# A change to a kernel

A Trainium2 kernel in raw Bass. Each change is traced through the code before it is run; then its result is given, and at the end why.

## The inputs

From the reference program:

~~~python
D_MODEL = 1024
BATCH = 1
SEQ = 512
DEPTH = 1
CHUNK = 64
EPS = 1e-6
GMLP_BLOCK = 128
GMLP_GROUPS = 4
GMLP_GROUP_DIM = 128
GMLP_WIDTH = GMLP_GROUPS * GMLP_GROUP_DIM
HG_HEADS = 8
HG_DK = 128
HG_DV = D_MODEL // HG_HEADS
HG_WIDTH = HG_HEADS * HG_DK
HG_VWIDTH = HG_HEADS * HG_DV
N_BRANCH = 2
D_FF = 4 * D_MODEL
IN_SPLITS = (GMLP_WIDTH, GMLP_WIDTH, HG_WIDTH, HG_WIDTH, HG_VWIDTH, HG_VWIDTH, D_MODEL, D_MODEL)
IN_COLS = sum(IN_SPLITS)
DEPTH_2 = 2
N_EVEN = (DEPTH_2 + 1) // 2
N_ODD = DEPTH_2 // 2
D_FF_2 = 2816
N_MOD = 9
ATT_HEADS = 4
ATT_QK_DIM = 64
ATT_V_DIM = 2 * ATT_QK_DIM
QK_COLS = ATT_HEADS * 2 * ATT_QK_DIM
ATT_WIDTH = ATT_HEADS * ATT_V_DIM
Q_BLOCK = 128
POOL_WINDOWS = (2, 4, 8, 16)
POOL_GROUPS = len(POOL_WINDOWS)
POOL_WIDTH = D_MODEL // 2
POOL_GROUP_DIM = POOL_WIDTH // POOL_GROUPS
AB_IN_WIDTH = 2 * QK_COLS + ATT_WIDTH + POOL_WIDTH
MIX_WIDTH = ATT_WIDTH + POOL_WIDTH
CONV_WIDTH = D_MODEL
CONV_K = 3
_drawn_inputs = setup_inputs
def setup_inputs(seed=0):
    out = dict(first_inputs(seed))
    for name, value in second_inputs(seed + 1).items():
        if name != "x":
            out[name + "_2"] = value
    return out
def setup_inputs(seed=0):
    import zlib
    import numpy as np
    out = dict(_drawn_inputs(seed))
    spreads = {}
    factors = {'gmlp_ln_g': 2.988,
     'gmlp_ln_b': 7.623,
     'hg_norm_g': 2.676,
     'qk_norm_g_2': 8.0,
     'lambda_q1_2': 64.0,
     'lambda_k1_2': 200.0,
     'lambda_q2_2': 4.299,
     'lambda_k2_2': 2.82,
     'subln_g_2': 2.913}
    for name, (base, spread) in spreads.items():
        noise = np.random.default_rng([zlib.crc32(name.encode()), seed]).standard_normal(out[name].shape)
        drawn = base * np.exp(spread * noise) if base else spread * noise
        out[name] = __import__('jax').numpy.asarray(drawn.astype(out[name].dtype))
    for name, factor in factors.items():
        out[name] = (out[name] * factor).astype(out[name].dtype)
    return out
~~~

## The kernel

This version passes the check below. Parts that the changes do not touch are left out, as marked.

~~~python
from contextlib import ExitStack
import concourse.bass as bass
from concourse import mybir
F32 = mybir.dt.float32
F32R = mybir.dt.float32r
I32 = mybir.dt.int32
U8 = mybir.dt.uint8
ALU = mybir.AluOpType
ACT = mybir.ActivationFunctionType
AX = mybir.AxisListType
ds = bass.ds
P = 128
EPS = 1e-6
class Steps:
    def __init__(self, sem, names, reps=1, base=0):
        self.sem, self.names, self.base, self.per = sem, list(names), base, len(names)
        assert len(set(self.names)) == self.per
        self.end = base + reps * self.per
        self.place = {n: k for k, n in enumerate(self.names)}
        self.cursor = 0
    def one(self, name):
        assert self.names[self.cursor % self.per] == name, (name, self.names[self.cursor % self.per])
        self.cursor += 1
        return 1
    def after(self, name, i=0):
        k = self.base + self.place[name] + 1
        return k + i * self.per if isinstance(i, int) else i * self.per + k
    def before(self, i=0):
        return self.base + i * self.per if isinstance(i, int) else i * self.per + self.base
# ... lines 30 to 37 left out
):
    _, S, D = x.shape
    DK = D // P
    NT = S // P
    PAN = 2 * P
    UNIT = DK * PAN
    GW = gmlp_ln_g.shape[1]
    FF = w_ff1.shape[2]
    FFG = FF // D
    FF2 = ffn_wg_2.shape[3]
    PAIRS = D // PAN
# ... lines 49 to 59 left out
    U_MIX = U_GM + 4
    U_OUT = U_MIX + 4 * PAIRS
    U_FF = U_OUT + 4
    u = U_FF + 8 * FFG
    GROUPS = []
# ... lines 65 to 68 left out
    U_FFN = {}
    U_AB = U_ABO = U_C = U_CO = 0
# ... lines 71 to 83 left out
    with ctx:
# ... lines 85 to 93 left out
        def sem(name):
            return ctx.enter_context(nc.semaphore(name))
        xT = sb("xT", [P, DK, S], F32)
        w_raw = sb("w_raw", [P, 2, UNIT], F32)
        w_hi = sb("w_hi", [P, 2, UNIT], F32R)
        w_lo = sb("w_lo", [P, 2, UNIT], F32R)
        a_hi = sb("a_hi", [P, DK, S], F32R)
        a_lo = sb("a_lo", [P, DK, S], F32R)
# ... lines 102 to 104 left out
        sq = sb("sq", [P, 2, S], F32)
        stats = sb("stats", [P, 2, S], F32)
        ssq, rstd = stats[:, 0, :], stats[:, 1, :]
        nt = sb("nt", [P, 2, S], F32)
        ev = sb("ev", [P, 2, 2 * S], F32)
        hid = sb("hid", [P, 2 * S], F32)
        ones = sb("ones", [P, P], F32)
# ... lines 112 to 121 left out
        eps_col = sb("eps_col", [P, 1], F32)
# ... lines 123 to 137 left out
        b_hi = ar("b_hi", [P, DK, S], F32R, 48)
        b_lo = ar("b_lo", [P, DK, S], F32R, 64)
# ... lines 140 to 187 left out
        po = ctx.enter_context(nc.psum_tensor("po", [P, 2, 2, S], F32))
        pm = ctx.enter_context(nc.psum_tensor("pm", [P, 4, S], F32))
        raw_landed = [sem("raw_landed0"), sem("raw_landed1")]
        hi_done = sem("weight_hi_act")
        lo_done = sem("weight_lo_dve")
        chunk_done = sem("chunk_done")
        out_taken = [sem("out_taken0"), sem("out_taken1")]
# ... lines 195 to 201 left out
        query_landed = [sem("query_landed0"), sem("query_landed1")]
        stored = [sem("stored0"), sem("stored1")]
# ... lines 204 to 209 stand in the diff
        s_m_act, s_m_dve = sem("mix_act"), sem("mix_dve")
        s_f_act, s_f_dve, s_ada = sem("ff_act"), sem("ff_dve"), sem("ada_dve")
# ... lines 212 to 214 left out
        s_w_act, s_w_dve = sem("ffn_act"), sem("ffn_dve")
        s_a_act, s_a_dve, s_a_pe = sem("at_act"), sem("at_dve"), sem("at_pe")
        s_c_act, s_c_dve = sem("cv_act"), sem("cv_dve")
        s_o_pe, s_o_dve = sem("out_pe"), sem("out_dve")
        pre_pe = Steps(s_pre_pe, ["vec", "b0", "b1"] + [f"x{k}" for k in range(DK)])
# ... lines 220 to 228 stand in the diff
            ba = norm_act[name].end
            names = [f"add{k}" for k in range(DK - 2)] + ["t0"]
            for k in range(1, DK):
                names += [f"t{k}", f"lo{k - 1}"]
            names += [f"lo{DK - 1}"]
            norm_dve[name] = Steps(s_n_dve, names, base=bd)
            bd = norm_dve[name].end
            norm_pe[name] = Steps(s_n_pe, ["sum"] + (["plain_sum"] if name == "00" else []), base=bp)
            bp = norm_pe[name].end
# ... lines 238 to 259 left out
        mix_dve = Steps(s_m_dve, ["m", "ml"], reps=PAIRS, base=1)
# ... lines 261 to 266 left out
        mods = Steps(s_mods, [f"{n}0{j}" for j in range(3) for n in ("gain", "gate")] + ["sub8", "pair"]
                     + [f"{n}1{j}" for j in range(3) for n in ("gain", "gate")])
        ffn_act, ffn_dve = {}, {}
        ba, bd = 0, 1
        for l in range(2):
            for j in range(2):
                for g, n in enumerate(GROUPS):
                    ffn_act[l, j, g] = Steps(s_w_act, ["hi"], reps=n // 2, base=ba)
                    ffn_dve[l, j, g] = Steps(s_w_dve, ["lo"], reps=n // 2, base=bd)
                    ba, bd = ffn_act[l, j, g].end, ffn_dve[l, j, g].end
# ... lines 277 to 321 left out
        cv_act = Steps(s_c_act, ["hi"], reps=PAIRS)
        cv_dve = Steps(s_c_dve, ["z"] + [f"{n}{it}{b}" for it in range(PAIRS) for n in ("y0", "y1", "y2", "lo")
                                         for b in range(2) if not (n == "lo" and b)])
# ... lines 325 to 327 left out
        def norm_cols(name):
            plain = {"mix": C_MIX, "ffn": C_FFN}
            if name in plain:
                return cols[:, plain[name]:plain[name] + DK], zero8[:, :]
            if name == "00":
                return pair_gain[:, :], mod[:, 0, 0:DK]
            l, j = int(name[0]), int(name[1])
            return mgain[:, 3 * l + j, :], mod[:, l, 3 * j * DK:(3 * j + 1) * DK]
# ... lines 336 to 340 left out
        def taken(eng, un, banks=2):
            s = un % 2
            eng.wait_ge(out_taken[s], un - s + 2 + banks)
        def wait_x(eng, name, k):
            if name == "mix":
                eng.wait_ge(s_pre_dve, pre_dve.after(f"x{k}"))
            else:
                taken(eng, x_unit[name] + k // 2, k % 2 + 1)
# ... lines 349 to 388 left out
            def square(w, u0, n=4):
                v = view(w)
                with sp.Fori(0, n // 2) as i:
                    for k in range(2):
                        load(k, at(i, 4, 2 * (u0 + k) - 2), v[:, :, ds(i * 2 * PAN + k * PAN, PAN)])
# ... lines 394 to 402 left out
            def ffn(l, j):
                vg, vu = view(ffn_wg_2[l, j]), view(ffn_wu_2[l, j])
                r0 = 0
                for g, n in enumerate(GROUPS):
                    u0 = U_FFN[l, j, g]
                    with sp.Fori(0, n // 2) as i:
                        load(0, at(i, 4, 2 * u0 - 2), vg[:, :, ds(i * PAN + r0, PAN)])
                        load(1, at(i, 4, 2 * u0), vu[:, :, ds(i * PAN + r0, PAN)])
                    square(ffn_wd_2[l, j, r0:r0 + n * P, :], u0 + n)
                    r0 += n * P
# ... lines 413 to 498 left out
        def _(pe):
            def product(slot, un, kc, hi, lo, wait_k=None, ks=None, between=None, wait_hi=None):
# ... lines 501 to 520 left out
                ks = ks or list(range(kc))
# ... lines 522 to 524 left out
                for k, b in order:
# ... lines 526 to 532 left out
                    wh = w_hi[:, slot, k * PAN + b * P:k * PAN + (b + 1) * P]
                    wl = w_lo[:, slot, k * PAN + b * P:k * PAN + (b + 1) * P]
# ... lines 535 to 540 left out
            def product_tokens(slot, un, wait_k=None, between=None):
                pe.wait_ge(lo_done, at(un, 2, 1))
                pe.wait_ge(out_taken[slot], at(un, 1, 2 - slot))
                o = po[:, slot, :, :].rearrange("p b (t n) -> p (b t) n", n=PAN)
                for t in range(NT):
                    if between is not None and t == NT // 2:
                        between()
                    for k in range(DK):
                        if wait_k is not None and t == 0:
                            wait_k(k)
                        if t == 0 and k == DK // 2:
                            pe.wait_ge(lo_done, at(un, 2, 2))
                        ah, al = a_hi[:, k, t * P:(t + 1) * P], a_lo[:, k, t * P:(t + 1) * P]
                        wh, wl = w_hi[:, slot, k * PAN:(k + 1) * PAN], w_lo[:, slot, k * PAN:(k + 1) * PAN]
                        pe.matmul(o[:, t, :], ah, wh, start=(k == 0), stop=False)
                        pe.matmul(o[:, t, :], ah, wl, start=False, stop=False)
# ... lines 557 to 562 stand in the diff
                for k in (DK - 2, DK - 1):
                    pe.wait_ge(s_n_act, norm_act[name].after(f"sq{k}"))
                    gains = sum_gain[:, k - (DK - 2), :] if name == "00" else ones[:, :]
                    mm = pe.matmul(pm[:, 0, :], gains, sq[:, k % 2, :], start=False, stop=(k == DK - 1))
                mm.then_inc(s_n_pe, norm_pe[name].one("sum"))
                if name == "00":
                    pe.wait_ge(s_fin_dve, fin_dve.after(f"p{DK - 1}"))
                    pe.matmul(pm[:, 1, :], ones[:, :], plain_ssq, start=True, stop=True)\
                        .then_inc(s_n_pe, norm_pe[name].one("plain_sum"))
            def normed(name):
                return lambda k: pe.wait_ge(norm_dve[name].sem, norm_dve[name].after(f"lo{k}"))
            def normed_hi(name):
                return lambda k: pe.wait_ge(s_n_act, norm_act[name].after(f"hi{k}"))
# ... lines 576 to 593 left out
            def sixteenth(slot, un, tokens, j):
# ... lines 595 to 597 left out
                if tokens:
                    o = po[:, slot, :, :].rearrange("p b (t n) -> p (b t) n", n=PAN)
                    t = j // 4
                    for k in range(2 * (j % 4), 2 * (j % 4) + 2):
                        ah, al = a_hi[:, k, t * P:(t + 1) * P], a_lo[:, k, t * P:(t + 1) * P]
                        wh, wl = w_hi[:, slot, k * PAN:(k + 1) * PAN], w_lo[:, slot, k * PAN:(k + 1) * PAN]
# ... lines 604 to 606 left out
                else:
                    b, k = divmod(j, DK)
                    wh = w_hi[:, slot, k * PAN + b * P:k * PAN + (b + 1) * P]
                    wl = w_lo[:, slot, k * PAN + b * P:k * PAN + (b + 1) * P]
# ... lines 611 to 620 left out
            def pair(p, tokens):
# ... lines 622 to 627 left out
                for n, v in enumerate([LV] + list(range(LV))):
# ... lines 629 to 636 left out
                    for t in range(2 * NT):
                        if v == LV:
                            ks, qs = kk[:, t * P:(t + 1) * P], qq[:, t * P:(t + 1) * P]
                        else:
                            ks, qs = kl[:, v % 2, t * P:(t + 1) * P], ql[:, v % 2, t * P // 2:(t + 1) * P // 2]
# ... lines 642 to 686 left out
            def branches(i, first=False):
                u0 = i * 4 + U_MIX
                if not first:
                    product(0, u0, DK, a_hi, a_lo)
                product(1, u0 + 1, GW // P, d_hi, d_lo,
                        lambda k: pe.wait_ge(s_g_dve, gm_dve.after(f"dl{k}")))
                product(0, u0 + 2, DK, a_hi, a_lo)
                product(1, u0 + 3, DK, c_hi, c_lo)
# ... lines 695 to 706 stand in the diff
                for r in range(4):
                    mm = pe.matmul(pm[:, 3, 0:AC], quarter_cols[:, r, :],
                                   ada_red[:, :].rearrange("p (j r) -> p j r", r=4)[:, :, r],
                                   start=(r == 0), stop=(r == 3))
# ... lines 711 to 719 stand in the diff
                    if v == 2:
                        modulation(g)
            hidden_group(0, first=True)
            with pe.Fori(1, FFG) as g:
# ... lines 724 to 743 stand in the diff
                    mm = pe.matmul(pm[:, 2 + b, :], half_ones[:, :], ev[:, v % 2, b * S:(b + 1) * S],
                                   start=True, stop=True)
# ... lines 746 to 775 left out
            def heads_step(un, j):
# ... lines 777 to 781 left out
                wh = w_hi[:, s, k * PAN + b * P:k * PAN + (b + 1) * P]
                wl = w_lo[:, s, k * PAN + b * P:k * PAN + (b + 1) * P]
# ... lines 784 to 788 left out
            def values_step(un, j):
# ... lines 790 to 795 left out
                for k in range(2 * (j % 4), 2 * (j % 4) + 2):
                    ah, al = a_hi[:, k, t * P:(t + 1) * P], a_lo[:, k, t * P:(t + 1) * P]
                    wh, wl = w_hi[:, s, k * PAN:(k + 1) * PAN], w_lo[:, s, k * PAN:(k + 1) * PAN]
# ... lines 799 to 804 left out
            def mixed_step(j):
# ... lines 806 to 812 left out
                wh = w_hi[:, s, k * PAN + b * P:k * PAN + (b + 1) * P]
                wl = w_lo[:, s, k * PAN + b * P:k * PAN + (b + 1) * P]
# ... lines 815 to 817 left out
                if j >= 14:
                    mm.then_inc(chunk_done, 1)
# ... lines 820 to 831 left out
                head_sum(1)
                scores(0)
# ... lines 834 to 842 stand in the diff
            product_tokens(0, U_AB + 4, between=second_sum_and_scores)
            pe.wait_ge(at_landed, 5 * 16)
            taken(pe, U_AB + 3)
# ... lines 846 to 880 left out
            output_sum(3)
# ... lines 882 to 896 stand in the diff
                taken(pe, U_END - 2)
                if t >= 2:
                    pe.wait_ge(s_o_dve, out_dve.after(f"c{t - 2}"))
                for k in range(DK):
                    mm = pe.transpose(pm[:, 2 * (t % 2) + k // 4, (k % 4) * P:(k % 4 + 1) * P],
                                      xT[:, k, t * P:(t + 1) * P], ident[:, :])
                mm.then_inc(s_o_pe, out_pe.one(f"t{t}"))
        @block.scalar
        def _(act):
            def done(un):
                act.wait_ge(chunk_done, at(un, 2, 2))
            def weight_hi(un, halves=(0, 1), s=0):
                for h in halves:
                    part = slice(h * UNIT // 2, (h + 1) * UNIT // 2)
                    if h == 0:
                        act.wait_ge(raw_landed[s], at(un - s, 8, 16))
                        if not (isinstance(un, int) and un < 2):
                            act.wait_ge(chunk_done, at(un, 2, -2))
# ... lines 915 to 921 stand in the diff
                    if u0 is not None and k in (0, 2, 4):
                        weight_hi(u0 + 2 + k // 2, s=(k // 2) % 2)
                    wait_x(act, name, k)
                    if k >= 2:
                        act.wait_ge(nd.sem, nd.after(f"add{k - 2}"))
                        if name == "00":
                            act.wait_ge(s_fin_dve, fin_dve.after(f"p{k - 2}"))
                    act.activation(sq[:, k % 2, :], xT[:, k, :], ACT.Square).then_inc(s_n_act, na.one(f"sq{k}"))
                if name == "mix":
                    weight_hi(0, s=0)
                act.wait_ge(s_n_pe, norm_pe[name].after("sum"))
                floor = eps2_col if name == "00" else eps_col
                act.activation(rstd[:, :], pm[:, 0, :], ACT.Ln, bias=floor[:, :], scale=1.0 / D)\
                    .then_inc(s_n_act, na.one("ln"))
                act.wait_ge(s_n_act, na.after("ln"))
                act.activation(rstd[:, :], rstd[:, :], ACT.Exp, scale=-0.5).then_inc(s_n_act, na.one("rstd"))
                shift = norm_cols(name)[1]
# ... lines 939 to 1159 left out
            def ffn(l, j, before):
                norm(f"{l}{2 * j}", before)
                for g, n in enumerate(GROUPS):
                    with act.Fori(0, n // 2) as i:
                        un = i * 2 + U_FFN[l, j, g]
                        done(un)
                        act.activation(ev[:, 0, :], po[:, 0, :, :].rearrange("p b n -> p (b n)"), ACT.Silu)\
                            .then_inc(out_taken[0], 2)
                        weight_hi(un + 2, s=0)
                        weight_hi(un + 3, (0,), s=1)
                        act.wait_ge(out_taken[1], un + 4)
                        act.activation(b_hi[:, ds(i * 2, 2), :].rearrange("p b n -> p (b n)"), hid[:, :], ACT.Copy)\
                            .then_inc(s_w_act, ffn_act[l, j, g].one("hi"))
                        weight_hi(un + 3, (1,), s=1)
                    if g + 1 < len(GROUPS):
                        for v in range(4):
                            weight_hi(U_FFN[l, j, g] + n + v + 2, s=v % 2)
                return U_FFN[l, j, len(GROUPS) - 1] + GROUPS[-1]
# ... lines 1178 to 1288 left out
            ffn_out = ffn(0, 1, U_ABO)
            ffn_out = ffn(1, 0, ffn_out)
# ... lines 1291 to 1302 left out
            ffn_out = ffn(1, 1, U_CO)
# ... lines 1304 to 1306 left out
        def _(dve):
            def done(un):
                dve.wait_ge(chunk_done, at(un, 2, 2))
            def weight_lo(un, halves=(0, 1), s=0):
                for h in halves:
                    part = slice(h * UNIT // 2, (h + 1) * UNIT // 2)
                    dve.wait_ge(hi_done, at(un, 2, h + 1))
                    dve.tensor_tensor(w_lo[:, s, part], w_raw[:, s, part], w_hi[:, s, part].bitcast(F32),
                                      ALU.subtract).then_inc(lo_done, 1)
            def add_squares(name, chunks):
                na, nd = norm_act[name], norm_dve[name]
                for k in chunks:
                    dve.wait_ge(s_n_act, na.after(f"sq{k}"))
                    if k:
                        dve.wait_ge(nd.sem, nd.after(f"add{k - 1}"))
                    if name == "00" and k == 0:
                        ins = dve.tensor_scalar(ssq[:, :], sq[:, 0, :], square_gain[:, 0:1], None, ALU.mult)
                    elif name == "00":
                        ins = dve.scalar_tensor_tensor(ssq[:, :], sq[:, k % 2, :], square_gain[:, k:k + 1], ssq[:, :],
                                                       ALU.mult, ALU.add)
                    elif k == 0:
                        ins = dve.tensor_copy(ssq[:, :], sq[:, 0, :])
                    else:
                        ins = dve.tensor_tensor(ssq[:, :], ssq[:, :], sq[:, k % 2, :], ALU.add)
                    ins.then_inc(nd.sem, nd.one(f"add{k}"))
                    if name == "00":
                        add_plain(k)
            def add_plain(k):
                dve.wait_ge(s_n_act, norm_act["00"].after(f"sq{k}"))
                if k:
                    dve.wait_ge(s_fin_dve, fin_dve.after(f"p{k - 1}"))
                    ins = dve.tensor_tensor(plain_ssq, plain_ssq, sq[:, k % 2, :], ALU.add)
# ... lines 1339 to 1344 stand in the diff
                if name == "00":
                    add_plain(DK - 2)
                    add_plain(DK - 1)
                dve.wait_ge(s_n_act, na.after("rstd"))
                def t(k):
                    if k >= 2:
                        dve.wait_ge(nd.sem, nd.after(f"lo{k - 2}"))
                    dve.scalar_tensor_tensor(nt[:, k % 2, :], xT[:, k, :], gain[:, k:k + 1], rstd[:, :],
                                             ALU.mult, ALU.mult).then_inc(nd.sem, nd.one(f"t{k}"))
                def lo(k):
                    dve.wait_ge(s_n_act, na.after(f"hi{k}"))
                    dve.scalar_tensor_tensor(a_lo[:, k, :], nt[:, k % 2, :], shift[:, k:k + 1],
                                             a_hi[:, k, :].bitcast(F32), ALU.add, ALU.subtract)\
                        .then_inc(nd.sem, nd.one(f"lo{k}"))
                t(0)
                for k in range(1, DK):
                    t(k)
                    lo(k - 1)
                    if k == DK - 2 and u0 is not None:
                        weight_lo(u0 + 5, (0,), s=1)
                lo(DK - 1)
                if name == "mix":
                    weight_lo(1, s=1)
                elif u0 is not None:
                    weight_lo(u0 + 5, (1,), s=1)
            def residual(u0, gates=None, then=None, more=True, beside=None):
                for v in range(4):
                    if then is not None and v:
# ... lines 1373 to 1387 stand in the diff
                        beside(v)
            for s in (s_h_dve, s_m_dve, s_f_dve, s_w_dve):
                dve.sem_inc(s, 1)
            for s in range(2):
                dve.sem_inc(out_taken[s], 2)
# ... lines 1393 to 1399 left out
            dve.tensor_scalar(c_act[:, :], c_act[:, :], 1.0, None, ALU.add).then_inc(s_pre_dve, pre_dve.one("c1"))
# ... lines 1401 to 1612 left out
            def add_ada(q, k):
                dve.wait_ge(ada_landed[k % 2], at(q, 8 * DK, 16 * (k // 2 + 1)))
                if k == 0:
                    if not isinstance(q, int) or q > 0:
                        dve.wait_ge(s_asum, asum.after("tr", q - 1))
                    ins = dve.tensor_scalar(ada_acc[:, :], ada_in[:, 0, :], c_act[:, 0:1], None, ALU.mult)
                else:
                    dve.wait_ge(s_ada, ada.after(f"a{k - 1}", q))
                    ins = dve.scalar_tensor_tensor(ada_acc[:, :], ada_in[:, k % 2, :], c_act[:, k:k + 1],
# ... lines 1622 to 1628 left out
            def sum_ada(q):
# ... lines 1630 to 1632 left out
                dve.tensor_reduce(ada_red[:, :], ada_tr[:, :].rearrange("p (b n) -> p b n", n=32),
                                  AX.X, ALU.add).then_inc(s_asum, asum.one("rd"))
            def add_bias(l, g):
                dve.wait_ge(s_mod_pe, mod_pe.after("mod", g + l * FFG))
                dve.tensor_tensor(mod[:, l, ds(g * AC, AC)], pm[:, 3, 0:AC], b_cols[:, l, ds(g * AC, AC)],
                                  ALU.add).then_inc(s_mod, mod_dve.one("mod"))
            def block_mods(l):
                dve.wait_ge(s_mod, (l + 1) * FFG)
                for j in range(3):
                    m = 3 * j * DK
                    dve.scalar_tensor_tensor(mgain[:, 3 * l + j, :], mod[:, l, m + DK:m + 2 * DK], 1.0,
                                             cols[:, C_NG + (3 * l + j) * DK:C_NG + (3 * l + j + 1) * DK],
                                             ALU.add, ALU.mult).then_inc(s_mods, mods.one(f"gain{l}{j}"))
# ... lines 1646 to 1652 stand in the diff
                for q in range(4):
                    dve.tensor_copy(quarter_cols[32 * q:32 * q + 32, r, 32 * r:32 * r + 32],
# ... lines 1655 to 1661 left out
            for k in (DK - 2, DK - 1):
                dve.tensor_scalar(sum_gain[:, k - (DK - 2), :], ones[:, :], square_gain[:, k:k + 1], None, ALU.mult)\
                    .then_inc(s_fin_dve, fin_dve.one(f"sum{k}"))
# ... lines 1665 to 1718 left out
            def final_norm_step(k):
                if k == 0:
                    dve.wait_ge(s_n_act, norm_act["00"].after("plain_rstd"))
                dve.scalar_tensor_tensor(xT[:, k, :], xT[:, k, :], cols[:, C_FINAL + k:C_FINAL + k + 1], plain_rstd,
                                         ALU.mult, ALU.mult).then_inc(s_fin_dve, fin_dve.one(f"x{k}"))
            def second_ada(m):
                if m % DK == 0 and m:
                    turn_ada(FFG + m // DK - 1)
                if m % DK == 1 and m > 1:
                    sum_ada(FFG + m // DK - 1)
                if m < FFG * DK:
                    add_ada(FFG + m // DK, m % DK)
# ... lines 1731 to 1737 stand in the diff
                    def pair(i, ada):
                        un = i * 2 + U_FFN[l, j, g]
                        weight_lo(un + 2, s=0)
# ... lines 1741 to 1746 left out
                        dve.wait_ge(out_taken[0], un + 4)
                        dve.wait_ge(s_w_dve, fd.before(i))
                        dve.tensor_tensor(hid[:, :], ev[:, 0, :], po[:, 1, :, :].rearrange("p b n -> p (b n)"),
                                          ALU.mult).then_inc(out_taken[1], 2)
                        weight_lo(un + 3, (0,), s=1)
                        dve.wait_ge(s_w_act, fa.after("hi", i))
# ... lines 1753 to 1765 left out
                    if (l, j, g) == (0, 0, 0):
                        dve.wait_ge(s_fin_dve, fin_dve.end)
                    residual(U_FFN[l, j, g] + n, gate[:, 3 * l + 2 * j, :],
                             {(0, 0): "01", (0, 1): "10", (1, 0): "11"}[l, j] if last and (l, j) != (1, 1) else None,
                             more=not last or (l, j) != (1, 1),
# ... lines 1771 to 1786 stand in the diff
                    dve.wait_ge(s_a_dve, at_dve.after("l0"))
                dve.tensor_tensor_reduce(lam_pr[:, :], lam_in[:, 2 * m, :], lam_in[:, 2 * m + 1, :], 1.0, 0.0,
                                         ALU.mult, ALU.add, small[:, 2 + m:3 + m])\
                    .then_inc(s_a_dve, at_dve.one(f"l{m}"))
            weight_lo(U_AB + 2, s=0)
            dve.wait_ge(s_a_act, at_act.after("lam"))
            dve.tensor_tensor(small[:, 4:5], small[:, 3:4], small[:, 2:3], ALU.subtract)\
                .then_inc(s_a_dve, at_dve.one("l2"))
# ... lines 1795 to 1800 stand in the diff
                for b in range(2):
                    dve.scalar_tensor_tensor(qk[:, 4 * b + v, :], po[:, v, b, :], cols[:, C_QG + b:C_QG + b + 1],
                                             ev[:, v, b * S:(b + 1) * S], ALU.mult, ALU.mult)\
                        .then_inc(out_taken[v], 1)
                weight_lo(U_AB + v + 4, s=v)
            def heads_kept(un, v):
# ... lines 1807 to 1810 left out
                dve.sem_inc(out_taken[un % 2], 2)
# ... lines 1812 to 1859 left out
            for k in range(N_T):
# ... lines 1861 to 1894 left out
                if k == 12:
                    weight_lo(U_ABO + 1, s=1)
                if k == 13:
                    output_lo(2)
            output_scaled(3)
# ... lines 1900 to 1908 stand in the diff
                u0 = U_C + 3 * it
                weight_lo(u0 + 2, s=u0 % 2)
                done(u0 + 1)
                taken(dve, u0)
                dve.tensor_tensor(cv[:, :, 2:S + 2], ev[:, it % 2, :].rearrange("p (b n) -> p b n", b=2),
                                  po[:, (u0 + 1) % 2, :, :], ALU.mult).then_inc(out_taken[(u0 + 1) % 2], 2)
                taken(dve, u0 + 1)
                for j in range(3):
                    for b in range(2):
                        wcol = cols[:, C_CONV + j * DK + 2 * it + b:C_CONV + j * DK + 2 * it + b + 1]
                        if j == 0:
                            ins = dve.tensor_scalar(cy[:, b, :], cv[:, b, 0:S], wcol, None, ALU.mult)
                        else:
                            dve.wait_ge(s_c_dve, cv_dve.after(f"y{j - 1}{it}{b}"))
                            ins = dve.scalar_tensor_tensor(cy[:, b, :], cv[:, b, j:S + j], wcol, cy[:, b, :],
# ... lines 1924 to 1949 left out
_OUTS = [((1, 512, 1024), "float32")]
def kernel(**inputs):
# ... lines 1952 to 1966 left out
    got = tuple(r.results[0][f"out_{i}_dram"] for i in range(len(_OUTS)))
    return got[0]
~~~

## The check

Each version is built for the chip and then run in the instruction-level simulator with its race detector on. The run must end, and the outputs must be finite and agree with the reference within bounds. A version can fail by a data race, a semaphore race, a deadlock, NaN or inf, wrong values, a read of memory that it has not written, or a refusal by the build. The simulator fills memory that was never written with NaN and refuses most reads of bytes that still belong to an earlier tile. The race detector takes semaphore waits and drains, with what follows from them, as order. Queue order serves between TensorE's matmuls and transposes, except in the row-tile case below; on another engine it does not order a compute instruction's write after an earlier compute instruction's read, whatever the distance. It also counts as data races, when nothing orders them, two engines on one PSUM bank and 32-partition quadrant, reads included; two matmuls from different row tiles of one tiling mode into one bank and quadrant; and two Pool instructions in which different Q7 cores both read or both write the same 16 partitions, the cores being counted from each operand's start partition. A wait on an engine's compute instruction covers its earlier compute instructions. Most reads of SBUF or PSUM bytes last written under another tensor's name are refused, padding included.

## Change 1, to the kernel above

~~~diff
--- before.py
+++ after.py
@@ -204,6 +204,7 @@
         s_pre_pe, s_pre_dve, s_pre_act = sem("pre_pe"), sem("pre_dve"), sem("pre_act")
         s_n_act, s_n_dve, s_n_pe = sem("norm_act"), sem("norm_dve"), sem("norm_pe")
         s_fin_dve = sem("final_norm_dve")
+        s_tail_pe, s_tail_dve = sem("tail_half_pe"), sem("tail_half_dve")
         s_r_act, s_r_dve = sem("gates_act"), sem("gates_dve")
         s_h_act, s_h_dve, s_h_pe = sem("hg_act"), sem("hg_dve"), sem("hg_pe")
         s_g_act, s_g_dve, s_g_pe = sem("gm_act"), sem("gm_dve"), sem("gm_pe")
@@ -220,9 +221,30 @@
         pre_dve = Steps(s_pre_dve, ["zero", "vec", "b0", "b1", "c1", "c2", "c3"] + [f"x{k}" for k in range(DK)])
         pre_act = Steps(s_pre_act, ["ec"])
         NORMS = ["mix", "ffn", "00", "01", "02", "10", "11", "12"]
+        TAIL = ["ffn", "01", "02", "10", "11", "12"]
+        H = [slice(0, S // 2), slice(S // 2, S)]
+        tail_pe, tail_dve = Steps(s_tail_pe, TAIL), Steps(s_tail_dve, TAIL)
         norm_act, norm_dve, norm_pe = {}, {}, {}
         ba = bd = bp = 0
         for name in NORMS:
+            if name in TAIL:
+                names = [f"sq{k}" for k in range(DK - 1)] + ["sq7a", "lna", "rstda", "hi0a", "hi1a", "sq7b"]
+                names += ["hi2a", "hi3a", "lnb", "hi4a", "rstdb", "hi5a", "hi6a", "hi7a"]
+                names += [f"hi{k}b" for k in range(DK)]
+                norm_act[name] = Steps(s_n_act, names, base=ba)
+                ba = norm_act[name].end
+                names = [f"add{k}" for k in range(DK - 1)] + ["t0a", "t1a"]
+                for k in range(2, DK):
+                    names += [f"lo{k - 2}a", f"t{k}a"]
+                names += ["t0b", "lo6a", "t1b", "lo7a"]
+                for k in range(2, DK):
+                    names += [f"lo{k - 2}b", f"t{k}b"]
+                names += ["lo6b", "lo7b"]
+                norm_dve[name] = Steps(s_n_dve, names, base=bd)
+                bd = norm_dve[name].end
+                norm_pe[name] = Steps(s_n_pe, ["suma", "sumb"], base=bp)
+                bp = norm_pe[name].end
+                continue
             names = [f"sq{k}" for k in range(DK)] + ["ln", "rstd"] + [f"hi{k}" for k in range(DK)]
             names += ["plain_ln", "plain_rstd"] if name == "00" else []
             norm_act[name] = Steps(s_n_act, names, base=ba)
@@ -557,6 +579,71 @@
                         mm = pe.matmul(o[:, t, :], al, wh, start=False, stop=(k == DK - 1))
                     if t % 2 == 1:
                         mm.then_inc(chunk_done, 1)
+            def product_tail(slot, un, kc, hi, lo, name, wait_k=None):
+                pe.wait_ge(lo_done, 2 * un + 1)
+                pe.wait_ge(out_taken[slot], un + 2 - slot)
+                for b, cols_ in ((0, slice(0, S)), (1, H[0]), (1, H[1])):
+                    for k in range(kc):
+                        if b == 0 and wait_k is not None:
+                            wait_k(k)
+                        if b == 0 and k == DK // 2:
+                            pe.wait_ge(lo_done, 2 * un + 2)
+                        wh = w_hi[:, slot, k * PAN + b * P:k * PAN + (b + 1) * P]
+                        wl = w_lo[:, slot, k * PAN + b * P:k * PAN + (b + 1) * P]
+                        o = pm[:, 2, cols_] if cols_ is H[1] else po[:, slot, b, cols_]
+                        pe.matmul(o, wh, hi[:, k, cols_], start=(k == 0), stop=False)
+                        pe.matmul(o, wh, lo[:, k, cols_], start=False, stop=False)
+                        mm = pe.matmul(o, wl, hi[:, k, cols_], start=False, stop=(k == kc - 1))
+                        if cols_ is H[1] and k == kc // 2 - 1:
+                            pe.wait_ge(norm_dve[name].sem, norm_dve[name].after(f"add{DK - 2}"))
+                            pe.matmul(pm[:, 0, H[0]], ones[:, :], ssq[:, H[0]], start=True, stop=False)
+                            pe.wait_ge(s_n_act, norm_act[name].after("sq7a"))
+                            pe.matmul(pm[:, 0, H[0]], ones[:, :], sq[:, 1, H[0]], start=False, stop=True)\
+                                .then_inc(s_n_pe, norm_pe[name].one("suma"))
+                    if cols_ is H[0]:
+                        mm.then_inc(s_tail_pe, tail_pe.one(name))
+                    else:
+                        mm.then_inc(chunk_done, 1)
+                pe.matmul(pm[:, 1, H[1]], ones[:, :], ssq[:, H[1]], start=True, stop=False)
+            def product_first(slot, un, name):
+                pe.wait_ge(lo_done, 2 * un + 2)
+                pe.wait_ge(out_taken[slot], un + 2 - slot)
+                for half, cols_ in zip("ab", H):
+                    for k in range(DK):
+                        pe.wait_ge(s_n_act, norm_act[name].after(f"hi{k}{half}"))
+                        for b in range(2):
+                            c = slice(k * PAN + b * P, k * PAN + (b + 1) * P)
+                            pe.matmul(po[:, slot, b, cols_], w_hi[:, slot, c], a_hi[:, k, cols_],
+                                      start=(k == 0), stop=False)
+                            pe.matmul(po[:, slot, b, cols_], w_lo[:, slot, c], a_hi[:, k, cols_],
+                                      start=False, stop=False)
+                        pe.wait_ge(norm_dve[name].sem, norm_dve[name].after(f"lo{k}{half}"))
+                        for b in range(2):
+                            c = slice(k * PAN + b * P, k * PAN + (b + 1) * P)
+                            mm = pe.matmul(po[:, slot, b, cols_], w_hi[:, slot, c], a_lo[:, k, cols_],
+                                           start=False, stop=(k == DK - 1))
+                            if half == "b" and k == DK - 1:
+                                mm.then_inc(chunk_done, 1)
+                        if half == "a" and k == 2:
+                            pe.wait_ge(s_n_act, norm_act[name].after("sq7b"))
+                            pe.matmul(pm[:, 1, H[1]], ones[:, :], sq[:, 1, H[1]], start=False, stop=True)\
+                                .then_inc(s_n_pe, norm_pe[name].one("sumb"))
+            def product_low_last(slot, un):
+                pe.wait_ge(hi_done, 2 * un + 1)
+                pe.wait_ge(out_taken[slot], un + 2 - slot)
+                for k in range(DK):
+                    if k == DK // 2:
+                        pe.wait_ge(hi_done, 2 * un + 2)
+                    for b in range(2):
+                        wh = w_hi[:, slot, k * PAN + b * P:k * PAN + (b + 1) * P]
+                        pe.matmul(po[:, slot, b, :], wh, a_hi[:, k, :], start=(k == 0), stop=False)
+                        pe.matmul(po[:, slot, b, :], wh, a_lo[:, k, :], start=False, stop=False)
+                pe.wait_ge(lo_done, 2 * un + 2)
+                for b in range(2):
+                    for k in range(DK):
+                        wl = w_lo[:, slot, k * PAN + b * P:k * PAN + (b + 1) * P]
+                        mm = pe.matmul(po[:, slot, b, :], wl, a_hi[:, k, :], start=False, stop=(k == DK - 1))
+                    mm.then_inc(chunk_done, 1)
             def norm_sum(name):
                 pe.wait_ge(norm_dve[name].sem, norm_dve[name].after(f"add{DK - 3}"))
                 pe.matmul(pm[:, 0, :], ones[:, :], ssq[:, :], start=True, stop=False)
@@ -695,12 +782,16 @@
             branches(0, first=True)
             with pe.Fori(1, PAIRS) as i:
                 branches(i)
-            def down(u0, kc, wait_k, ks=None):
-                with pe.Fori(0, 2) as i:
-                    for v in range(2):
-                        product(v, i * 2 + u0 + v, kc, b_hi, b_lo, wait_k if v == 0 else None, ks)
-            down(U_OUT, DK, lambda k: pe.wait_ge(s_m_dve, mix_dve.after("ml", k // 2)))
-            norm_sum("ffn")
+            def down(u0, kc, wait_k, then=None):
+                if then is None:
+                    with pe.Fori(0, 2) as i:
+                        for v in range(2):
+                            product(v, i * 2 + u0 + v, kc, b_hi, b_lo, wait_k if v == 0 else None)
+                    return
+                for v in range(3):
+                    product(v % 2, u0 + v, kc, b_hi, b_lo, wait_k if v == 0 else None)
+                product_tail(1, u0 + 3, kc, b_hi, b_lo, then)
+            down(U_OUT, DK, lambda k: pe.wait_ge(s_m_dve, mix_dve.after("ml", k // 2)), "ffn")
             def modulation(q):
                 pe.wait_ge(s_asum, asum.after("rd", q))
                 pe.wait_ge(masks_ready, LV + 4 + 17)
@@ -711,9 +802,11 @@
                 mm.then_inc(s_mod_pe, mod_pe.one("mod"))
             def hidden_group(g, first=False):
                 u0 = g * 8 + U_FF
-                for v in range(4):
-                    product(v % 2, u0 + v, DK, a_hi, a_lo, normed("ffn") if first and v == 0 else None,
-                            wait_hi=normed_hi("ffn") if first and v == 0 else None)
+                if first:
+                    product_first(0, u0, "ffn")
+                    product_low_last(1, u0 + 1)
+                for v in range(2 if first else 0, 4):
+                    product(v % 2, u0 + v, DK, a_hi, a_lo)
                 for v in range(4):
                     product(v % 2, u0 + 4 + v, DK, b_hi, b_lo,
                             (lambda k: pe.wait_ge(s_f_dve, ff_dve.after(f"lo{k // 2}", g))) if v == 0 else None)
@@ -724,20 +817,28 @@
                 hidden_group(g)
             def ffn(l, j):
                 name = f"{l}{2 * j}"
-                norm_sum(name)
+                then = {(0, 0): "01", (0, 1): "10", (1, 0): "11"}.get((l, j))
+                if name == "00":
+                    norm_sum(name)
                 for g, n in enumerate(GROUPS):
                     u0 = U_FFN[l, j, g]
-                    with pe.Fori(0, n // 2) as i:
-                        product(0, i * 2 + u0, DK, a_hi, a_lo, normed(name) if g == 0 else None,
-                                wait_hi=normed_hi(name) if g == 0 else None)
+                    if g == 0:
+                        if name == "00":
+                            product(0, u0, DK, a_hi, a_lo, normed(name), wait_hi=normed_hi(name))
+                            product(1, u0 + 1, DK, a_hi, a_lo)
+                        else:
+                            product_first(0, u0, name)
+                            product_low_last(1, u0 + 1)
+                    with pe.Fori(0 if g else 1, n // 2) as i:
+                        product(0, i * 2 + u0, DK, a_hi, a_lo)
                         product(1, i * 2 + u0 + 1, DK, a_hi, a_lo)
                     if name == "00" and g == 2:
                         modulation(FFG + 2)
-                    down(u0 + n, n, lambda k: pe.wait_ge(s_w_dve, ffn_dve[l, j, g].after("lo", k // 2)))
+                    down(u0 + n, n, lambda k: pe.wait_ge(s_w_dve, ffn_dve[l, j, g].after("lo", k // 2)),
+                         then if g == len(GROUPS) - 1 else None)
                     if name == "00" and g < 2:
                         modulation(FFG + g)
             ffn(0, 0)
-            norm_sum("01")
             def head_sum(v):
                 pe.wait_ge(s_a_act, at_act.after(f"sq{v}"))
                 for b in range(2):
@@ -834,9 +935,9 @@
             def first_sum():
                 pe.wait_ge(s_mod, mod_dve.end)
                 head_sum(0)
-            product(0, U_AB, DK, a_hi, a_lo, normed("01"), wait_hi=normed_hi("01"))
+            product_first(0, U_AB, "01")
+            product_low_last(1, U_AB + 1)
             modulation(2 * FFG - 1)
-            product(1, U_AB + 1, DK, a_hi, a_lo)
             product(0, U_AB + 2, DK, a_hi, a_lo)
             product(1, U_AB + 3, DK, a_hi, a_lo, between=first_sum)
             pe.wait_ge(s_a_act, at_act.after("ln0"))
@@ -882,15 +983,14 @@
             fill(at_fill, 64 - at_fill)
             product(1, U_ABO + 1, DK, b_hi, b_lo)
             product(0, U_ABO + 2, DK, b_hi, b_lo)
-            product(1, U_ABO + 3, DK, b_hi, b_lo)
+            product_tail(1, U_ABO + 3, DK, b_hi, b_lo, "02")
             ffn(0, 1)
             ffn(1, 0)
-            norm_sum("11")
-            with pe.Fori(0, PAIRS // 2) as i:
-                for m in range(6):
-                    product(m % 2, i * 6 + U_C + m, DK, a_hi, a_lo, normed("11") if m == 0 else None,
-                            wait_hi=normed_hi("11") if m == 0 else None)
-            down(U_CO, DK, lambda k: pe.wait_ge(s_c_dve, cv_dve.after(f"lo{k // 2}0")))
+            product_first(0, U_C, "11")
+            product_low_last(1, U_C + 1)
+            for m in range(2, 12):
+                product(m % 2, U_C + m, DK, a_hi, a_lo)
+            down(U_CO, DK, lambda k: pe.wait_ge(s_c_dve, cv_dve.after(f"lo{k // 2}0")), "12")
             ffn(1, 1)
             for t in range(NT):
                 taken(pe, U_END - 1)
@@ -915,7 +1015,57 @@
                     act.activation(w_hi[:, s, part], w_raw[:, s, part], ACT.Copy).then_inc(hi_done, 1)
             def log_exp_table():
                 act.preload_act_table_set("natural_log_exp_and_others")
+            def norm_halves(name, u0):
+                na, nd = norm_act[name], norm_dve[name]
+                log_exp_table()
+                shift = norm_cols(name)[1]
+                def square(k, cols_, step):
+                    act.activation(sq[:, k % 2, cols_], xT[:, k, cols_], ACT.Square).then_inc(s_n_act, na.one(step))
+                def log(half):
+                    act.wait_ge(s_n_pe, norm_pe[name].after(f"sum{half}"))
+                    c = H["ab".index(half)]
+                    act.activation(rstd[:, c], pm[:, "ab".index(half), c], ACT.Ln, bias=eps_col[:, :], scale=1.0 / D)\
+                        .then_inc(s_n_act, na.one(f"ln{half}"))
+                def root(half):
+                    act.wait_ge(s_n_act, na.after(f"ln{half}"))
+                    c = H["ab".index(half)]
+                    act.activation(rstd[:, c], rstd[:, c], ACT.Exp, scale=-0.5).then_inc(s_n_act, na.one(f"rstd{half}"))
+                def hi(k, half):
+                    act.wait_ge(nd.sem, nd.after(f"t{k}{half}"))
+                    c = H["ab".index(half)]
+                    act.activation(a_hi[:, k, c], nt[:, k % 2, c], ACT.Identity, bias=shift[:, k:k + 1])\
+                        .then_inc(s_n_act, na.one(f"hi{k}{half}"))
+                for k in range(DK - 1):
+                    if k in (0, 2, 4):
+                        weight_hi(u0 + 2 + k // 2, s=(k // 2) % 2)
+                    wait_x(act, name, k)
+                    if k >= 2:
+                        act.wait_ge(nd.sem, nd.after(f"add{k - 2}"))
+                    square(k, slice(0, S), f"sq{k}")
+                act.wait_ge(s_tail_dve, tail_dve.after(name))
+                act.wait_ge(nd.sem, nd.after(f"add{DK - 3}"))
+                square(DK - 1, H[0], "sq7a")
+                log("a")
+                root("a")
+                hi(0, "a")
+                hi(1, "a")
+                wait_x(act, name, DK - 1)
+                square(DK - 1, H[1], "sq7b")
+                hi(2, "a")
+                hi(3, "a")
+                log("b")
+                hi(4, "a")
+                root("b")
+                for k in range(5, DK):
+                    hi(k, "a")
+                for k in range(DK):
+                    hi(k, "b")
+                    if k in (3, 6):
+                        weight_hi(u0 + 5, (k // 3 - 1,), s=1)
             def norm(name, u0=None):
+                if name in TAIL:
+                    norm_halves(name, u0)
+                    return
                 na, nd = norm_act[name], norm_dve[name]
                 log_exp_table()
                 for k in range(DK):
@@ -1339,6 +1489,39 @@
                 else:
                     ins = dve.tensor_copy(plain_ssq, sq[:, 0, :])
                 ins.then_inc(s_fin_dve, fin_dve.one(f"p{k}"))
+            def norm_halves(name, u0, rest):
+                na, nd = norm_act[name], norm_dve[name]
+                gain, shift = norm_cols(name)
+                def t(k, half):
+                    if k >= 2:
+                        dve.wait_ge(nd.sem, nd.after(f"lo{k - 2}{half}"))
+                    c = H["ab".index(half)]
+                    dve.scalar_tensor_tensor(nt[:, k % 2, c], xT[:, k, c], gain[:, k:k + 1], rstd[:, c],
+                                             ALU.mult, ALU.mult).then_inc(nd.sem, nd.one(f"t{k}{half}"))
+                def lo(k, half):
+                    dve.wait_ge(s_n_act, na.after(f"hi{k}{half}"))
+                    c = H["ab".index(half)]
+                    dve.scalar_tensor_tensor(a_lo[:, k, c], nt[:, k % 2, c], shift[:, k:k + 1],
+                                             a_hi[:, k, c].bitcast(F32), ALU.add, ALU.subtract)\
+                        .then_inc(nd.sem, nd.one(f"lo{k}{half}"))
+                dve.wait_ge(s_n_act, na.after("rstda"))
+                t(0, "a")
+                t(1, "a")
+                rest()
+                for k in range(2, DK):
+                    lo(k - 2, "a")
+                    t(k, "a")
+                dve.wait_ge(s_n_act, na.after("rstdb"))
+                t(0, "b")
+                lo(DK - 2, "a")
+                t(1, "b")
+                lo(DK - 1, "a")
+                for k in range(2, DK):
+                    lo(k - 2, "b")
+                    t(k, "b")
+                lo(DK - 2, "b")
+                lo(DK - 1, "b")
+                weight_lo(u0 + 5, s=1)
             def norm(name, u0=None):
                 na, nd = norm_act[name], norm_dve[name]
                 gain, shift = norm_cols(name)
@@ -1373,15 +1556,26 @@
                         add_squares(then, (2 * v - 2, 2 * v - 1))
                     s = (u0 + v) % 2
                     dve.wait_ge(out_taken[s], u0 + v - s + 2)
-                    for b in range(2):
-                        dve.wait_ge(chunk_done, 2 * (u0 + v) + b + 1)
+                    def gated(b, cols_=slice(0, S), s=s, v=v):
                         c = 2 * v + b
+                        got = pm[:, 2, cols_] if cols_ is H[1] else po[:, s, b, cols_]
                         if gates is None:
-                            ins = dve.tensor_tensor(xT[:, c, :], po[:, s, b, :], xT[:, c, :], ALU.add)
-                        else:
-                            ins = dve.scalar_tensor_tensor(xT[:, c, :], po[:, s, b, :], gates[:, c:c + 1],
-                                                           xT[:, c, :], ALU.mult, ALU.add)
-                        ins.then_inc(out_taken[s], 1)
+                            return dve.tensor_tensor(xT[:, c, cols_], got, xT[:, c, cols_], ALU.add)
+                        return dve.scalar_tensor_tensor(xT[:, c, cols_], got, gates[:, c:c + 1], xT[:, c, cols_],
+                                                        ALU.mult, ALU.add)
+                    dve.wait_ge(chunk_done, 2 * (u0 + v) + 1)
+                    gated(0).then_inc(out_taken[s], 1)
+                    if v == 3 and then in TAIL:
+                        dve.wait_ge(s_tail_pe, tail_pe.after(then))
+                        gated(1, H[0]).then_inc(s_tail_dve, tail_dve.one(then))
+                        add_squares(then, (DK - 2,))
+                        def rest():
+                            dve.wait_ge(chunk_done, 2 * (u0 + 3) + 2)
+                            gated(1, H[1]).then_inc(out_taken[s], 1)
+                        norm_halves(then, u0, rest)
+                        break
+                    dve.wait_ge(chunk_done, 2 * (u0 + v) + 2)
+                    gated(1).then_inc(out_taken[s], 1)
                     if v < 2 or (more and (v == 2 or then is None)):
                         weight_lo(u0 + v + 2, s=s)
                     if beside is not None:
@@ -1646,7 +1840,6 @@
                     dve.tensor_scalar(gate[:, 3 * l + j, :], mod[:, l, m + 2 * DK:m + 3 * DK],
                                       1.0 if j == 1 else 0.5, None, ALU.mult).then_inc(s_mods, mods.one(f"gate{l}{j}"))
             residual(U_OUT, then="ffn", beside=lambda v: add_ada(0, v) if v < 3 else None)
-            norm("ffn", U_OUT)
             dve.memset(quarter_cols[:, :, :], 0.0).then_inc(masks_ready, 1)
             dve.wait_ge(masks_ready, LV + 5)
             for r in range(4):
@@ -1731,7 +1924,8 @@
                 if m in (13, 25, 31):
                     add_bias(1, (13, 25, 31).index(m))
             def ffn(l, j, before):
-                norm(f"{l}{2 * j}", before)
+                if (l, j) == (0, 0):
+                    norm("00", before)
                 for g, n in enumerate(GROUPS):
                     fd, fa = ffn_dve[l, j, g], ffn_act[l, j, g]
                     m0 = U_FFN[l, j, g] - U_FFN[l, j, 0]
@@ -1771,16 +1965,13 @@
                              beside=(lambda v: second_ada(m0 + n + v) if m0 + n + v <= FFG * DK else None)
                              if (l, j) == (0, 0) else None)
                 return U_FFN[l, j, len(GROUPS) - 1] + GROUPS[-1]
-            ffn_out = ffn(0, 0, U_FF + 8 * FFG - 4)
-            norm("01", ffn_out)
+            ffn(0, 0, U_FF + 8 * FFG - 4)
             sum_ada(2 * FFG - 1)
             for k in range(15):
                 ins = dve.memset(small[:, 16 + k:17 + k], 1.0 / (k + 1))
             ins.then_inc(s_a_dve, at_dve.one("inv"))
             dve.tensor_scalar(cols[:, C_QG:C_QG + 1], cols[:, C_QG:C_QG + 1], 0.125, None, ALU.mult)\
                 .then_inc(s_a_dve, at_dve.one("qs"))
-            add_bias(1, FFG - 1)
-            block_mods(1)
             dve.wait_ge(at_landed, 5 * 16)
             for m in range(2):
                 if m:
@@ -1795,6 +1986,8 @@
             dve.wait_ge(s_a_dve, at_dve.after("l2"))
             dve.tensor_scalar(small[:, 4:5], small[:, 4:5], -LAM_INIT, None, ALU.add)\
                 .then_inc(s_a_dve, at_dve.one("l3"))
+            add_bias(1, FFG - 1)
+            block_mods(1)
             weight_lo(U_AB + 3, s=1)
             for v in range(2):
                 dve.wait_ge(s_a_act, at_act.after(f"rs{v}"))
@@ -1900,9 +2093,8 @@
             output_lo(3)
             dve.wait_ge(s_mods, mods.end)
             residual(U_ABO, gate[:, 1, :], "02")
-            ffn_out = ffn(0, 1, U_ABO)
-            ffn_out = ffn(1, 0, ffn_out)
-            norm("11", ffn_out)
+            ffn(0, 1, U_ABO)
+            ffn(1, 0, U_FFN[0, 1, len(GROUPS) - 1] + GROUPS[-1])
             dve.memset(cv[:, :, 0:2], 0.0).then_inc(s_c_dve, cv_dve.one("z"))
             dve.wait_ge(s_c_dve, cv_dve.after("z"))
             for it in range(PAIRS):
~~~

### Trace

**1. Hunks, in order.**
- Two semaphores are added: `s_tail_pe` and `s_tail_dve`.
- `Steps` for `TAIL` = ffn, 01, 02, 10, 11, 12 are split into halves `a` and `b`, with `H` as the two 256-column slices.
- PE gains three functions. `product_tail` uses po slot 1, pm banks 0, 1 and 2. `product_first` uses po slot 0 and pm bank 1. `product_low_last` uses po slot 1.
- `down`, `hidden_group`, `ffn`, the U_AB products and the U_C products are rewired.
- ACT gains `norm_halves` (sq, rstd, a_hi, weight_hi of u0+5).
- DVE gains `norm_halves` (nt, a_lo, weight_lo of u0+5). `residual` is split and ends in `break`.
- The separate DVE `norm` calls are removed, and `add_bias(1, FFG-1)` with `block_mods(1)` moves after `l3`.

**2. Do the `Steps` cursors match the issue order?**
ACT issues sq0..sq6, sq7a, lna, rstda, hi0a, hi1a, sq7b, hi2a, hi3a, lnb, hi4a, rstdb, hi5a..hi7a, hi0b..hi7b. The name list is the same.
DVE issues add0..add6, t0a, t1a, then lo0a, t2a up to lo5a, t7a, then t0b, lo6a, t1b, lo7a, then the b half. This also matches.
`residual` adds chunks 0–5 at v=1..3 and chunk 6 before `norm_halves`. The TAIL order is the execution order on PE and DVE, so the tail values run 1 to 6.

**3. Tail product, u0+3 in slot 1.**
b=0 gives chunk_done 2(u0+3)+1. Columns H0 of b=1 raise `s_tail_pe`. Columns H1 go to `pm[:, 2, H[1]]` and give 2(u0+3)+2.
DVE `gated(1, H[0])` reads po bank (1,1) while PE writes pm bank 2, which is another bank. `rest()` waits chunk_done 2(u0+3)+2 and then reads pm bank 2, while PE may write pm bank 1.
out_taken[1] receives one increment from `gated(0)` and one from `rest()`, so two for the unit. `wait_x` for k=7 needs both.

**4. Can PE's inner wait deadlock?**
At k = kc//2-1 of H1, PE waits add6 and sq7a. add6 needs sq6, which needs `gated(0)`; that needs only the b=0 chunk. `gated(1, H[0])` needs the H0 increment, already issued. sq7a needs `s_tail_dve` and add5. Nothing here needs the H1 chunk.
DVE then waits rstda, which follows suma, and only then runs `rest()`. PE reaches the end of H1 without DVE. No cycle appears.

**5. Second half of the cycle.**
PE issues sumb after half a, k=2, having waited lo2a and sq7b. ACT needs sumb before hi4a. lo2a needs hi2a, which precedes `log("b")`. DVE may then stop at lo4a until hi4a, but PE at k=2 does not need lo4a.
`root("b")` waits only lnb. DVE waits rstdb after t7a. t7a needs hi5a, which ACT issues after rstdb without needing t0b. hi0b then waits t0b, which DVE issues after rstdb. The chain moves forward.

**6. Weights.**
DVE does weight_lo of u0+2, u0+3 and u0+4 at v=0, 1, 2, so `product_first` on u0+4 finds lo_done 2un+2. weight_lo(u0+5) comes at the end of `norm_halves`. ACT's weight_hi(u0+5) is issued after hi3b and hi6b (`k // 3 - 1` is 0, then 1), and its chunk_done wait 2(u0+3)+2 is met by the tail.
`product_low_last` waits hi_done first and lo_done later; neither producer waits for unit u0+5. With a kc=6 last group (22 chunks in three even groups of at most 8 leave at least 6), `k == DK // 2` is still reached.

**7. PSUM accumulation bits.**
`start=True` clears a whole bank's bits on the written quadrants, as the Trainium skill's PSUM page states. In `product_first`, half b's start at k=0 comes after half a's last matmul, so half a's data is only left in place.
suma opens bank 0 while the bank 2 group is open; these are different banks. The bank 1 group stays open from the end of `product_tail` to sumb, and nothing printed on PE in that interval writes bank 1: `product_first` starts next at ffn, U_AB, the ffn bodies and U_C. The sum is add0..add6 plus square 7, complete for both halves.

**8. Races on SBUF.**
- **sq:** sq7b writes H1 and PE reads H0, which is disjoint. The next norm's sq1 follows sumb through ACT's own wait.
- **rstd:** lnb writes H1 while DVE reads H0.
- **nt:** t(k) waits lo(k-2) of its half, and lo waits hi.
- **xT:** chunk 7 H0 reaches t7a through tail_dve, sq7a, rstda. H1 reaches t7b through out_taken, sq7b, rstdb.
- **a_hi:** hi0a overwrites it after suma, a PE increment that covers earlier products.
- **ssq:** PE's H1 read precedes sumb, which DVE has waited for through rstdb before any later add0.

**9. The `break` skips `weight_lo` and `beside` at v=3.**
With `then` set, v=3 issued no weight_lo before either. For "ffn", the lambda returns None at v=3. In ffn(0,0), 22+12 = 34 units give m = 33 at v=3, above FFG*DK = 32, so it was already None. `sum_ada(2*FFG-1)` still follows explicitly.

**10. Does the moved `add_bias` block PE?**
PE runs `modulation(2*FFG-1)` after unit U_AB+1. It needs `sum_ada(7)`, issued by DVE after weight_lo(U_AB+1). DVE's lam steps come before `add_bias` and also preceded weight_lo(U_AB+3) earlier, so they add no dependency. `first_sum` waits `mod_dve.end` inside U_AB+3, whose lo follows `block_mods(1)`. pm bank 3 is therefore read before `head_sum` rewrites it. mgain of layer 1 is used from "10" on, behind `s_mods, mods.end`.

**11. Reuse of pm bank 2 by the tail.**
For "10", "11" and "12" the last bank 2 reader is normally the earlier `rest()`, which PE has waited past through sumb or lo. For "ffn" and "02" the earlier readers feed b_hi or b_lo, consumed before the tail; some of those lines are left out. Elided uses of the old step names or of the name `H` cannot be checked either.

**12. Operands.**
New matmuls use F32 with F32 or F32R with F32R, at most 512 columns in one bank. DVE instructions take one PSUM input. Ln reads PSUM on ACT. All are legal forms already in use.

**13. Weighing.**
No fault stands on the printed lines. The riskiest access is `gated(1, H[1])` reading pm bank 2 beside PE's activity. It is closed by `dve.wait_ge(chunk_done, 2 * (u0 + 3) + 2)` and by the next PE write going to bank 1. The forecast is a pass, with residual risk in the elided attention and mix lines.

Verdict before the run: it passes the check (chance of passing: 85 in 100).

### Result

The version passed the check. It also gave the right result on a Trainium2 chip.

## Why change 1 passed

A near version failed with a data race:

~~~text
PsumBankConflict: PSUM bank conflict (core 0): DVE READ(po) and the earlier PE WRITE(po) both use PSUM bank 3, partitions 0-31, and nothing orders them: the earlier instruction is PE instruction #2550 and engine DVE is only synchronized with PE instructions through #2538.
Prior Instruction I-3118 :  PE Matmult out=[dt.float32@po_set+1792:[[2048, 128], [1, 256]]] in=[dt.float32r@b_hi_85_set+1792:[[4096, 128], [1, 256]], dt.float32r@w_lo_52_set+2944:[[4096, 128], [1, 128]]] start_tensor_calc=False stop_tensor_calc=False tile_size=(128, 128) tile_position=(0, 0) 
[cut]
~~~

From that version to this one:

~~~diff
--- before.py
+++ after.py
@@ -591,5 +591,5 @@
                         wh = w_hi[:, slot, k * PAN + b * P:k * PAN + (b + 1) * P]
                         wl = w_lo[:, slot, k * PAN + b * P:k * PAN + (b + 1) * P]
-                        o = po[:, slot, b, cols_]
+                        o = pm[:, 2, cols_] if cols_ is H[1] else po[:, slot, b, cols_]
                         pe.matmul(o, wh, hi[:, k, cols_], start=(k == 0), stop=False)
                         pe.matmul(o, wh, lo[:, k, cols_], start=False, stop=False)
@@ -1559,8 +1559,9 @@
                     def gated(b, cols_=slice(0, S), s=s, v=v):
                         c = 2 * v + b
+                        got = pm[:, 2, cols_] if cols_ is H[1] else po[:, s, b, cols_]
                         if gates is None:
-                            return dve.tensor_tensor(xT[:, c, cols_], po[:, s, b, cols_], xT[:, c, cols_], ALU.add)
-                        return dve.scalar_tensor_tensor(xT[:, c, cols_], po[:, s, b, cols_], gates[:, c:c + 1],
-                                                        xT[:, c, cols_], ALU.mult, ALU.add)
+                            return dve.tensor_tensor(xT[:, c, cols_], got, xT[:, c, cols_], ALU.add)
+                        return dve.scalar_tensor_tensor(xT[:, c, cols_], got, gates[:, c:c + 1], xT[:, c, cols_],
+                                                        ALU.mult, ALU.add)
                     dve.wait_ge(chunk_done, 2 * (u0 + v) + 1)
                     gated(0).then_inc(out_taken[s], 1)
~~~

The place most likely to break is the DVE read of the first half of chunk 7, `gated(1, H[0])`. It starts once `s_tail_pe` counts the H0 columns, while PE is still multiplying the H1 columns. Disjoint columns give no protection. By the PSUM page of the Trainium skill and by the check, two engines may not use one bank and 32-partition quadrant unordered.

The near version kept both halves in `po[:, slot, b, cols_]`. Its message shows the result. Offset 1792 is 1024 + 512 + 256: slot 1, b = 1, column 256, so H1 of bank 3. The operands `b_hi` at 1792 and `w_lo` at 2944 both give k = 3. PE instruction #2550 lies 12 past #2538, which is four k of three matmuls each. DVE is therefore synchronized likely to the last H0 matmul, whose increment is `tail_pe.one(name)`, and the conflicting access is likely `gated(1, H[0])`.

Here `o = pm[:, 2, cols_] if cols_ is H[1] else po[:, slot, b, cols_]` moves H1 to another bank, and `got` reads it from there. That read in `rest()` waits on `chunk_done` at 2(u0+3)+2, after the H1 matmuls, and PE next writes bank 1 of `pm` and slot 0 of `po`. suma, written amid H1, goes to bank 0 of `pm`.

The trace in hindsight. The forecast was right. Step 3 decided it: DVE "reads po bank (1,1) while PE writes pm bank 2, which is another bank", which is exactly the line that separates this version from the near one. Step 13 named the neighbouring read, `gated(1, H[1])`, as riskiest; its closing wait is printed and holds.



Recounted: m = 33 against FFG*DK = 32, and the `chunk_done` wait 2(u0+5)-2 = 2(u0+3)+2. Step 6 rests on group sizes whose lines are left out. Step 11 left the bank 2 readers before "ffn" and "02" partly open; the clean run settles those in the simulator.

To carry over. When a consumer on another engine is let in after half of a matmul's columns, check that the remaining columns are written to a different PSUM bank or are ordered after the consumer's read, since a semaphore on the first half does not order the second half's writes in the same bank and quadrant.
